# Sample tokens moved out of the main projection into a column-tiled side path, with the SBUF and PSUM tags re-divided to match

A Trainium2 kernel in Tile, reviewed for correctness before it was run.

## The reference

~~~python
import math
import jax, jax.numpy as jnp
from jax import lax
import numpy as np
D_MODEL = 1024
BATCH = 1
SEQ = 1024
DEPTH = 1
DEC_BATCH = 8
DEC_SEQ = 4
PAST_LEN = 8192
PAGE_SIZE = 128
MIX_WIDTH = D_MODEL
A_WIDTH = MIX_WIDTH // 2
B_WIDTH = MIX_WIDTH - A_WIDTH
A_HEAD_DIM = 128
A_KEY_DIM = 128
A_HEADS = A_WIDTH // A_HEAD_DIM
A_QK = A_HEADS * A_KEY_DIM
CONV_WIDTH = 31
CHUNK = 64
EPS = 1e-6
IN_WIDTH = A_QK + A_QK + A_WIDTH + A_WIDTH + 2 * B_WIDTH + B_WIDTH
kernel_name = "hymba_hgrn2_conformer_conv_step"
def rmsnorm(x, g):
    xf = x.astype(jnp.float32)
    y = xf * lax.rsqrt(jnp.mean(xf * xf, axis=-1, keepdims=True) + EPS)
    return (y * g.astype(jnp.float32)).astype(x.dtype)
def layernorm(x, g, b):
    xf = x.astype(jnp.float32)
    mu = jnp.mean(xf, axis=-1, keepdims=True)
    var = jnp.mean(jnp.square(xf - mu), axis=-1, keepdims=True)
    y = (xf - mu) * lax.rsqrt(var + EPS)
    return (y * g.astype(jnp.float32) + b.astype(jnp.float32)).astype(x.dtype)
def hgrn2_chunked(q, k, v, logf, s0):
    n, t, h, dk = q.shape
    dv = v.shape[-1]
    c = math.gcd(t, CHUNK)
    nc = t // c
    def to_chunks(a):
        return a.astype(jnp.float32).reshape(n, nc, c, h, a.shape[-1]).transpose(1, 0, 3, 2, 4)
    qc, kc, vc, gc = to_chunks(q), to_chunks(k), to_chunks(v), to_chunks(logf)
    causal = jnp.tril(jnp.ones((c, c), dtype=bool))[:, :, None]
    def step(s, inp):
        qb, kb, vb, gb = inp
        g = jnp.cumsum(gb, axis=2)
        diff = g[:, :, :, None, :] - g[:, :, None, :, :]
        decay = jnp.exp(jnp.where(causal, diff, -jnp.inf))
        scores = jnp.einsum('nhtd,nhsd,nhtsd->nhts', qb, kb, decay)
        o = (jnp.einsum('nhts,nhsv->nhtv', scores, vb)
             + jnp.einsum('nhtd,nhdv->nhtv', qb * jnp.exp(g), s))
        g_last = g[:, :, -1:, :]
        s_new = (jnp.exp(g_last[:, :, 0, :])[..., None] * s
                 + jnp.einsum('nhsd,nhsv->nhdv', kb * jnp.exp(g_last - g), vb))
        return s_new, o
    s_fin, oc = lax.scan(step, s0.astype(jnp.float32), (qc, kc, vc, gc))
    o = oc.transpose(1, 0, 3, 2, 4).reshape(n, t, h, dv)
    return o, s_fin
def causal_dwconv(u, buf, w, b):
    full = jnp.concatenate([buf.astype(u.dtype), u], axis=1)
    y = lax.conv_general_dilated(full, w.astype(u.dtype)[:, None, :], (1,), 'VALID',
                                 dimension_numbers=('NWC', 'WIO', 'NWC'),
                                 feature_group_count=u.shape[-1])
    return y + b.astype(u.dtype), full[:, -(CONV_WIDTH - 1):]
def mixer_layer(x, s0, conv_buf, norm_g, w_in, lb, a_norm_g, b_glu, conv_w, conv_b, ln_g, ln_b, w_out):
    n, t, _ = x.shape
    h = rmsnorm(x, norm_g)
    proj = h @ w_in.astype(h.dtype)
    s1 = A_QK
    s2 = s1 + A_QK
    s3 = s2 + A_WIDTH
    s4 = s3 + A_WIDTH
    s5 = s4 + 2 * B_WIDTH
    q, fp, i, za, glu, zb = jnp.split(proj, [s1, s2, s3, s4, s5], axis=-1)
    q = jax.nn.silu(q)
    lbf = lb.astype(jnp.float32)
    f = lbf + (1.0 - lbf) * jax.nn.sigmoid(fp.astype(jnp.float32))
    k = 1.0 - f
    logf = jnp.log(f)
    heads = lambda a, d: a.reshape(n, t, A_HEADS, d)
    o_a, s_new = hgrn2_chunked(heads(q, A_KEY_DIM), heads(k, A_KEY_DIM),
                               heads(i, A_HEAD_DIM), heads(logf, A_KEY_DIM), s0)
    o_a = rmsnorm(o_a, a_norm_g).astype(x.dtype).reshape(n, t, A_WIDTH) * jax.nn.silu(za)
    glu = glu + b_glu.astype(glu.dtype)
    u = glu[..., :B_WIDTH] * jax.nn.sigmoid(glu[..., B_WIDTH:])
    cv, buf_new = causal_dwconv(u, conv_buf, conv_w, conv_b)
    o_b = jax.nn.silu(layernorm(cv, ln_g, ln_b)) * jax.nn.silu(zb)
    out = jnp.concatenate([o_a, o_b], axis=-1) @ w_out.astype(x.dtype)
    return x + out, s_new, buf_new
def setup_inputs(seed: int = 0) -> dict:
    key = jax.random.key(seed)
    ks = jax.random.split(key, 16)
    f32 = jnp.float32
    return {
        "x_prompt": jax.random.normal(ks[0], (BATCH, SEQ, D_MODEL), f32),
        "x_sample": jax.random.normal(ks[1], (DEC_BATCH, DEC_SEQ, D_MODEL), f32),
        "state_hgrn": 0.5 * jax.random.normal(ks[2], (DEPTH, DEC_BATCH, A_HEADS, A_KEY_DIM, A_HEAD_DIM), f32),
        "state_conv": 0.5 * jax.random.normal(ks[3], (DEPTH, DEC_BATCH, CONV_WIDTH - 1, B_WIDTH), f32),
        "norm_in_g": 1.0 + 0.05 * jax.random.normal(ks[4], (DEPTH, D_MODEL), f32),
        "w_in": jax.random.normal(ks[5], (DEPTH, D_MODEL, IN_WIDTH), f32) * D_MODEL ** -0.5,
        "lb_logits": 0.5 * jax.random.normal(ks[6], (DEPTH + 1, A_QK), f32),
        "hgrn_norm_g": 1.0 + 0.05 * jax.random.normal(ks[7], (DEPTH, A_HEAD_DIM), f32),
        "b_glu": 0.02 * jax.random.normal(ks[8], (DEPTH, 2 * B_WIDTH), f32),
        "conv_w": jax.random.normal(ks[9], (DEPTH, CONV_WIDTH, B_WIDTH), f32) * CONV_WIDTH ** -0.5,
        "conv_b": 0.02 * jax.random.normal(ks[10], (DEPTH, B_WIDTH), f32),
        "ln_g": 1.0 + 0.05 * jax.random.normal(ks[11], (DEPTH, B_WIDTH), f32),
        "ln_b": 0.02 * jax.random.normal(ks[12], (DEPTH, B_WIDTH), f32),
        "w_out": jax.random.normal(ks[13], (DEPTH, MIX_WIDTH, D_MODEL), f32) * MIX_WIDTH ** -0.5,
        "final_norm_g": 1.0 + 0.05 * jax.random.normal(ks[14], (D_MODEL,), f32),
    }
def reference(x_prompt, x_sample, state_hgrn, state_conv, norm_in_g, w_in, lb_logits, hgrn_norm_g,
              b_glu, conv_w, conv_b, ln_g, ln_b, w_out, final_norm_g):
    lb_all = jnp.cumsum(jax.nn.softmax(lb_logits.astype(jnp.float32), axis=0), axis=0)
    hp, hs = x_prompt, x_sample
    sp_list, cp_list, ss_list, cs_list = [], [], [], []
    for l in range(DEPTH):
        lw = (norm_in_g[l], w_in[l], lb_all[l], hgrn_norm_g[l], b_glu[l], conv_w[l], conv_b[l],
              ln_g[l], ln_b[l], w_out[l])
        s0p = jnp.zeros((hp.shape[0], A_HEADS, A_KEY_DIM, A_HEAD_DIM), jnp.float32)
        c0p = jnp.zeros((hp.shape[0], CONV_WIDTH - 1, B_WIDTH), hp.dtype)
        hp, sp, cp = mixer_layer(hp, s0p, c0p, *lw)
        hs, ss, cs = mixer_layer(hs, state_hgrn[l], state_conv[l], *lw)
        sp_list.append(sp)
        cp_list.append(cp)
        ss_list.append(ss)
        cs_list.append(cs)
    y_prompt = rmsnorm(hp, final_norm_g)
    y_sample = rmsnorm(hs, final_norm_g)
    new_state_hgrn_prompt = jnp.stack(sp_list)
    new_state_conv_prompt = jnp.stack(cp_list)
    new_state_hgrn_sample = jnp.stack(ss_list)
    new_state_conv_sample = jnp.stack(cs_list)
    return (y_prompt, y_sample, new_state_hgrn_prompt, new_state_conv_prompt, new_state_hgrn_sample, new_state_conv_sample)
_drawn_inputs = setup_inputs
def setup_inputs(seed=0):
    import zlib
    import numpy as np
    out = dict(_drawn_inputs(seed))
    spreads = {}
    factors = {'hgrn_norm_g': 2.821, 'b_glu': 2.808, 'conv_b': 5.86, 'ln_g': 4.094, 'ln_b': 8.0}
    for name, (base, spread) in spreads.items():
        noise = np.random.default_rng([zlib.crc32(name.encode()), seed]).standard_normal(out[name].shape)
        drawn = base * np.exp(spread * noise) if base else spread * noise
        out[name] = __import__('jax').numpy.asarray(drawn.astype(out[name].dtype))
    for name, factor in factors.items():
        out[name] = (out[name] * factor).astype(out[name].dtype)
    return out
~~~

## The kernel before

This version passed the check below.

Parts that the change does not touch are left out, as marked.

~~~python
import math
from contextlib import ExitStack
from functools import partial
import concourse.bass as bass
import concourse.tile as tile
from concourse import mybir
from concourse.masks import make_identity
F32 = mybir.dt.float32
BF16 = mybir.dt.bfloat16
F32R = mybir.dt.float32r
U8 = mybir.dt.uint8
I32 = mybir.dt.int32
AF = mybir.ActivationFunctionType
ALU = mybir.AluOpType
AX = mybir.AxisListType
P = 128
D = 1024
SEQ = 1024
NB = 8
NS = 4
ST = NB * NS
TOK = SEQ + ST
MB = 352
KO = 8
H = 4
CW = 31
PAD = CW - 1
UW = PAD + SEQ
UEND = UW + NB * (PAD + NS)
EPS = 1e-6
LB_MIN = 0.02
VPOS = 4
LEAD = 10.0
HU = 3
NWARM = 12
X1 = 2
LHP = 2000
HP = 3000
BQ, BF, BI, BZA, BGA, BGB, BZB = 0, 4, 8, 12, 16, 20, 24
C_HG = 0
C_BGLU = 1
C_CW = 9
C_CB = C_CW + 4 * CW
C_LNG = C_CB + 4
C_LNB = C_LNG + 4
C_LOG = C_LNB + 4
C_END = C_LOG + 8
LEVELS = (64, 32, 16, 8, 4, 2, 1)
NMASK = 2 + len(LEVELS)
class Clock:
    def __init__(self, eng, cost):
        self.eng, self.cost, self.ns = eng, cost, 0.0
    def __getattr__(self, name):
        f = getattr(self.eng, name)
        def g(*a, **k):
            self.ns += self.cost(name, a, k)
            return f(*a, **k)
        return g
def _free(ap):
    n = 1
    for d in ap.shape[1:]:
        n *= d
    return n
def _dve_ns(name, a, k):
    n = _free(a[0])
    return 90 + n / 0.96 * (2 if "scan" in name else 1)
def _pe_ns(name, a, k):
    rhs = k.get("rhs")
    n = _free(a[0])
    if rhs is None:
        return 109
    return max(107, n / 2.4) if rhs.dtype == F32R else max(60, 4 * n / 2.4)
def emit(nc, tc, h, fast, flag_out=None):
    HW = 6 if fast else 5
    with ExitStack() as ctx:
        pool = ctx.enter_context(tc.tile_pool(name="sb%d" % fast, bufs=1))
        psp = ctx.enter_context(
            tc.tile_pool(name="ps%d" % fast, bufs=1, space=bass.MemoryType.PSUM)
        )
        def sb(shape, tag, bufs=1, dt=F32):
            return pool.tile(shape, dt, tag=tag, name=tag, bufs=bufs)
        def big(dt=F32, w=TOK):
            return pool.tile([P, 4, w], dt, tag="big", name="big", bufs=6)
        def bank(tag, bufs):
            return psp.tile([P, 512], F32, tag=tag, name=tag, bufs=bufs)
        def mmbank():
            return bank("mm", 4)
        def aux():
            return bank("aux", 2)
        S = nc.scalar
        V, T = Clock(nc.vector, _dve_ns), Clock(nc.tensor, _pe_ns)
        ident = sb([P, P], "ident")
        make_identity(nc, ident)
        eps = sb([P, 1], "eps")
        nc.vector.memset(eps, EPS)
        avgr = sb([P, P], "avg", dt=F32R)
        avg = avgr.bitcast(F32)
        av = sb([P, P], "st", 5)
        nc.vector.memset(av, 1.0 / P)
        nc.vector.tensor_copy(avgr, av)
        xT = [[big(F32R) for _ in range(2)] for _ in range(2)]
        wih = big(F32R, D).rearrange("p a (b n) -> p (a b) n", n=512)
        wil = []
        gin = sb([P, D], "u", 2)
        vt = sb([P, 8, 512], "vt")
        vs = sb([P, P], "vs")
        xsT = sb([P, KO, ST], "ho", 2)
        X = {"raw": 1, "u": 2, "wh": 2, "qkg": 5}
        XTAG = ("raw", "u", "wh", "wh", "raw", "qkg", "u", "wh", "qkg")
        def load_x(tb):
            n = P if tb < 8 else ST
            xr = sb([P, D], XTAG[tb], X[XTAG[tb]])
            src = h["xp"][tb * P : (tb + 1) * P, :] if tb < 8 else h["xs"]
            nc.sync.dma_start(xr[0:n, :], src)
            return xr, n
        def prep_x(tb, xr, n):
            sq = sb([P, 1], "ss", 4)
            junk = sb([P, D], "hw", HW, BF16)
            S.activation(junk[0:n, :], xr[0:n, :], AF.Square, accum_out=sq[0:n, :])
            S.activation(sq[0:n, :], sq[0:n, :], AF.Ln, bias=eps[0:n, :], scale=1.0 / D)
            S.activation(sq[0:n, :], sq[0:n, :], AF.Exp, scale=-0.5)
            V.scalar_tensor_tensor(
                xr[0:n, :], xr[0:n, :], sq[0:n, :], gin[0:n, :], ALU.mult, ALU.mult
            )
            for hf in range(2):
                tp = aux() if hf else mmbank()
                for k in range(4):
                    ko = hf * 4 + k
                    T.transpose(
                        tp[:, k * n : (k + 1) * n],
                        xr[0:n, ko * P : (ko + 1) * P],
                        ident[0:n, 0:n],
                    )
                src = tp[:, 0 : 4 * n].rearrange("p (k t) -> p k t", t=n)
                hi = xT[0][hf][:, :, tb * P : tb * P + n]
                S.copy(hi, src)
                if tb == 8:
                    S.copy(xsT[:, 4 * hf : 4 * hf + 4, :], src)
                V.tensor_tensor(
                    xT[1][hf][:, :, tb * P : tb * P + n], src, hi.bitcast(F32), ALU.subtract
                )
        def v_block(tb):
            ps = bank(("ops", "ptps")[tb % 2], 1)
            i = 0
            for ko in range(KO):
                for a, b in ((0, 0), (0, 1), (1, 0)):
                    T.matmul(
                        ps,
                        lhsT=xT[a][ko // 4][:, ko % 4, tb * P : (tb + 1) * P],
                        rhs=wih[:, ko, :] if b == 0 else wil[ko // 2][:, ko % 2, :],
                        start=(i == 0),
                        stop=(i == 23),
                    )
                    i += 1
            S.copy(vt[:, tb, :], ps)
        def col_tiles(ps, n, first, last, lhsT, w):
            for j in range(4):
                T.matmul(
                    ps[j * ST : (j + 1) * ST, 0:n],
                    lhsT=lhsT,
                    rhs=w(j),
                    start=first,
                    stop=last,
                    tile_position=(0, j * ST),
                )
        S.preload_act_table_set("natural_log_exp_and_others")
        warm = mmbank()
        for _ in range(NWARM):
            T.matmul(warm[:, 0:P], lhsT=avg, rhs=avg, start=True, stop=True)
        xs = {0: load_x(0)}
        nc.sync.dma_start(gin, h["gin"].partition_broadcast(P))
        wrs = []
        for j in range(4):
            wr = sb([P, 2, 512], "wraw" if j < 2 else "wl", 2)
            nc.sync.dma_start(wr, h["wi"][:, 2 * j : 2 * j + 2, :])
            wrs.append(wr)
            if j == X1:
                xs[1] = load_x(1)
        xs[8] = load_x(8)
        prep_x(0, *xs[0])
        for j in range(4):
            dst = wih[:, 2 * j : 2 * j + 2, :]
            S.copy(dst, wrs[j])
            wil.append(sb([P, 2, 512], "qkg", 5, F32R))
            V.tensor_tensor(wil[j], wrs[j], dst.bitcast(F32), ALU.subtract)
            if j == X1:
                prep_x(1, *xs[1])
        prep_x(8, *xs[8])
        vps = mmbank()
        for j in range(4):
            for k in range(2):
                ko = 2 * j + k
                col_tiles(
                    vps,
                    P,
                    ko == 0,
                    ko == KO - 1,
                    xsT[:, ko, :],
                    lambda q: wrs[j][:, k, q * P : (q + 1) * P],
                )
        S.copy(vs, vps[:, 0:P])
        for tb in range(2, 8):
            prep_x(tb, *load_x(tb))
        cols = sb([P, C_END], "cols")
        nc.sync.dma_start(cols, h["cols"])
        nmask = 1 if fast else NMASK
        masks = sb([P, nmask, P], "masks", dt=U8)
        smask = sb([P, nmask, ST], "smask", dt=U8)
        for m0 in range(0, nmask, 5):
            m1 = min(nmask, m0 + 5)
            mr = sb([P, 5, P], "raw", 1, I32)
            nc.sync.dma_start(mr[:, 0 : m1 - m0, :], h["masks"][:, m0:m1, :])
# ... lines 213 to 222 left out
        nc.gpsimd.memset(rsts, 1.0)
        nc.gpsimd.memset(rsts.rearrange("p (c t) -> p c t", t=NS)[:, :, 0:1], 0.0)
        pts = [sb([P, 2, P], "pt%d" % i) for i in range(2)]
        for t in pts:
            nc.gpsimd.memset(t, 0.0)
        qzs = [sb([P, NB * (ST + NS)], "qz%d" % i) for i in range(1)]
        for t in qzs:
            nc.gpsimd.memset(t, 0.0)
        bones = sb([P, P], "bones")
        nc.sync.dma_start(bones, h["bones"])
        ptss = sb([P, ST], "pts")
        nc.gpsimd.memset(ptss, 0.0)
        lb = sb([P, 4], "lb")
        omlb = sb([P, 4], "omlb")
        nomlb = sb([P, 4], "nomlb")
        l0 = cols[:, C_LOG : C_LOG + 4]
        l1 = cols[:, C_LOG + 4 : C_LOG + 8]
        lt = sb([P, 12], "lt")
        V.tensor_tensor(lt[:, 0:4], l0, l1, ALU.max)
        V.tensor_tensor(lt[:, 4:8], l0, lt[:, 0:4], ALU.subtract)
        V.tensor_tensor(lt[:, 8:12], l1, lt[:, 0:4], ALU.subtract)
        S.activation(lt[:, 4:12], lt[:, 4:12], AF.Exp)
        V.tensor_tensor(lt[:, 0:4], lt[:, 4:8], lt[:, 8:12], ALU.add)
        V.reciprocal(lt[:, 0:4], lt[:, 0:4])
        V.tensor_tensor(lb, lt[:, 4:8], lt[:, 0:4], ALU.mult)
        V.tensor_scalar(omlb, lb, -1.0, 1.0, ALU.mult, ALU.add)
        V.tensor_scalar(nomlb, lb, -1.0, None, ALU.add)
        wsum = sb([P, 60], "wsum")
        cb2 = sb([P, 4], "cb2")
        wv4 = cols[:, C_CW : C_CW + 4 * CW].rearrange("p (c j) -> p c j", j=CW)
        V.tensor_tensor(
            wsum.rearrange("p (c j) -> p c j", j=15), wv4[:, :, 0:30:2], wv4[:, :, 1:30:2], ALU.add
        )
        V.tensor_tensor(
            cb2, cols[:, C_CB : C_CB + 4], cols[:, C_CB : C_CB + 4], ALU.add
        )
        def load_w(blk):
            with tc.high_priority(HP):
                wr = sb([P, KO, P], "wraw", 2)
                nc.sync.dma_start(wr, h["win"][blk])
                hi = sb([P, KO, P], "wh", 2, F32R)
                lo = sb([P, KO, P], "wl", 2, F32R)
                S.copy(hi, wr)
                V.tensor_tensor(lo, wr, hi.bitcast(F32), ALU.subtract)
            return hi, lo
        def after(ins, prev):
            tc.add_manual_dep(
                getattr(ins, "ins", ins),
                getattr(prev, "ins", prev).name,
                mybir.DependencyInfo(mybir.DependencyClass.NoSync, mybir.DependencyReason.DATA),
                reason="activation table sets in batches",
            )
        def lnexp_after(prev):
            after(S.preload_act_table_set("natural_log_exp_and_others"), prev)
        bg = []
        hq = []
        hdone = set()
        def step(q):
            while q:
                try:
                    next(q[0])
                    return
                except StopIteration:
                    q.pop(0)
        def drain(n=1):
            for _ in range(n):
                step(bg)
        def pump():
            for _ in range(HU):
                step(hq)
            while bg and V.ns < T.ns + LEAD * 1000:
                step(bg)
        def project(w, evac, ndrain, nbs=(2, 0, 1), more=()):
            pss = []
            for nb in range(3):
                ps = mmbank()
                i = 0
                for ko in range(KO):
                    for a, b in ((0, 0), (0, 1), (1, 0)):
                        T.matmul(
                            ps[:, 0:MB],
                            lhsT=w[b][:, ko, :],
                            rhs=xT[a][ko // 4][:, ko % 4, nb * MB : (nb + 1) * MB],
                            start=(i == 0),
                            stop=(i == 23),
                        )
                        i += 1
                pss.append(ps)
                if nb < 2 and ndrain:
                    pump()
            with tc.high_priority(HP):
                last = None
                for nb in nbs:
                    for ins in evac(nb, pss[nb][:, 0:MB]):
                        if last is not None:
                            after(ins, last)
                        last = ins
                for f in more:
                    ins = f()
                    after(ins, last)
                    last = ins
                if last is not None:
                    lnexp_after(last)
            if ndrain:
                pump()
        def act_into(dst, func, bias=0.0):
            def f(nb, ps):
                return [S.activation(dst[:, nb * MB : (nb + 1) * MB], ps, func, bias=bias)]
            return f
        cv = big()
        late = {}
        def hgrn(hd, q, k, g):
            vcols = slice(hd * P, (hd + 1) * P)
            rows = slice(hd * ST, (hd + 1) * ST)
            ptps = late["ptps"]
            st = None
            for hf in range(2):
                c0 = hf * 512
                gv = g[:, c0 : c0 + 512]
                qv = q[:, c0 : c0 + 512]
                kv = k[:, c0 : c0 + 512]
                def hw():
                    return sb([P, 512], "hw", HW)
                def rel(blk, idx, src=gv, n=512, mk=hw):
                    d = mk()
                    v = src.rearrange("p (c t) -> p c t", t=blk)
                    V.tensor_tensor(
                        d.rearrange("p (c t) -> p c t", t=blk),
                        v,
                        v[:, :, idx : idx + 1].to_broadcast([P, n // blk, blk]),
                        ALU.subtract,
                    )
                    return d
                def level(hs, src=gv, n=512, mk=hw, qq=qv, kk=kv):
                    blk = 2 * hs
                    d = rel(blk, hs - 1, src, n, mk)
                    d3 = d.rearrange("p (c t) -> p c t", t=blk)
                    q3 = qq.rearrange("p (c t) -> p c t", t=blk)
# ... lines 361 to 366 left out
                    return d
                def base(blk, idx, src=gv, n=512, mk=hw, qq=qv, kk=kv):
                    d = rel(blk, idx, src, n, mk)
                    kb = mk()
                    S.activation(kb, d, AF.Exp, scale=-1.0)
# ... lines 372 to 374 left out
                    return d, kb
                def masked(dst, src, m):
                    V.copy_predicated(dst, m, src)
                eg = sb([P, 4], "eg", 2)
                S.activation(eg, gv.rearrange("p (c t) -> p c t", t=P)[:, :, P - 1], AF.Exp)
                ki = hw()
                for c in range(4):
                    S.activation(
                        ki[:, c * P : (c + 1) * P],
                        gv[:, c * P : (c + 1) * P],
                        AF.Exp,
                        bias=gv[:, (c + 1) * P - 1 : (c + 1) * P],
                        scale=-1.0,
                    )
                V.tensor_tensor(ki, ki, kv, ALU.mult)
                kps = aux()
                for c in range(4):
                    T.transpose(kps[:, c * P : (c + 1) * P], ki[:, c * P : (c + 1) * P], ident)
                kT = sb([P, 512], "ho", 2)
                S.copy(kT, kps)
                yield
                dps = aux()
                for c in range(4):
                    T.matmul(
                        dps[:, c * P : (c + 1) * P],
                        lhsT=kT[:, c * P : (c + 1) * P],
                        rhs=vt[:, hf * 4 + c, vcols],
                        start=True,
                        stop=True,
                    )
                sts = []
                for c in range(4):
                    sts.append(st)
                    ns = sb([P, P], "st", 5)
                    dp = dps[:, c * P : (c + 1) * P]
                    if st is None:
                        V.tensor_copy(ns, dp)
                    else:
                        V.scalar_tensor_tensor(
                            ns, st, eg[:, c : c + 1], dp, ALU.mult, ALU.add
# ... lines 415 to 587 left out
            for hb in range(2):
# ... lines 589 to 595 left out
                dps = aux()
                T.matmul(dps, lhsT=kT, rhs=vm, start=True, stop=True)
                for b in range(4):
                    bb = hb * 4 + b
# ... lines 600 to 608 left out
            yield
            yield from head_norm(hd, SEQ, ST, ops)
            hdone.add(hd)
        def head_norm(hd, c0, n, ops):
            lo = sb([P, 512], "ho", 2, F32R)
            hi = sb([P, 512], "ho", 2, F32R)
            r = late["mixa"][:, hd, c0 : c0 + n]
            S.activation(hi[:, 0:n], ops[:, 0:n], AF.Square)
            S.activation(r, ops[:, 0:n], AF.Square)
            V.tensor_tensor(lo[:, 0:n], r, hi[:, 0:n].bitcast(F32), ALU.subtract)
            ms = aux()
            mean(ms[:, 0:n], hi[:, 0:n], lo[:, 0:n])
            S.activation(r, ms[:, 0:n], AF.Ln, bias=eps)
            S.activation(r, r, AF.Exp, scale=-0.5)
            V.scalar_tensor_tensor(
# ... lines 624 to 626 left out
        def conv(c, u):
            y = cv[:, c, 0:SEQ]
            def tap(j):
                return cols[:, C_CW + c * CW + j : C_CW + c * CW + j + 1]
            us = u[:, UW:UEND].rearrange("p (b t) -> p b t", t=PAD + NS)
            wv = cols[:, C_CW + c * CW : C_CW + (c + 1) * CW]
            ys = cv[:, c, SEQ:TOK].rearrange("p (b t) -> p t b", t=NS)
            for t2 in range(0, NS, 2):
                pr = sb([P, 2, NB, CW], "cq", 2)
                for t in range(2):
                    V.tensor_tensor(
                        pr[:, t],
                        us[:, :, t2 + t : t2 + t + CW],
                        wv.unsqueeze(1).to_broadcast([P, NB, CW]),
                        ALU.mult,
                    )
                V.tensor_reduce(ys[:, t2 : t2 + 2], pr, axis=AX.X, op=ALU.add)
            V.tensor_scalar(
                cv[:, c, SEQ:TOK], cv[:, c, SEQ:TOK], cols[:, C_CB + c : C_CB + c + 1], None, ALU.add
            )
            yield
# ... lines 648 to 653 left out
            cb = cols[:, C_CB + c : C_CB + c + 1]
            S.activation(q0, uo[:, 15:527], AF.Identity, bias=cb, scale=tap(30))
            S.activation(q1, ue[:, 15:527], AF.Copy, scale=tap(29))
            yield
            for i in range(14, -1, -1):
                lo = 15 - i
                for acc, src, w in (
                    (q0[:, lo:], uo[:, 15 : 527 - lo], tap(2 * i)),
                    (q1[:, lo - 1 :], ue[:, 15 : 527 - lo + 1], tap(2 * i + 1)),
                ):
                    if i == 14 and acc.shape[-1] == 512:
                        continue
                    V.scalar_tensor_tensor(acc, src, w, acc, ALU.mult, ALU.add)
                    yield
            V.tensor_tensor(sm, ue[:, 15:527], sm, ALU.add)
            S.activation(r, sm, AF.Identity, bias=cb2[:, c : c + 1], scale=tap(30))
            V.tensor_tensor(r, r, q0, ALU.subtract)
            yield
            V.tensor_tensor(r[:, 1:], r[:, 1:], q1[:, 0:511], ALU.subtract)
            V.tensor_tensor(q0, q0, q1, ALU.add)
            yield
            for i in range(14, -1, -1):
                lo = 15 - i
                w2 = wsum[:, c * 15 + i : c * 15 + i + 1]
                V.scalar_tensor_tensor(
                    r[:, lo:], sm[:, 0 : 512 - lo], w2, r[:, lo:], ALU.mult, ALU.add
                )
                yield
        def glu_evac(u, func, bias):
            us = u[:, UW:UEND].rearrange("p (b t) -> p b t", t=PAD + NS)
            def f(nb, ps):
                n = min(MB, SEQ - nb * MB)
                parts = [(u[:, PAD + nb * MB : PAD + nb * MB + n], ps[:, 0:n])]
                if n < MB:
                    parts.append((us[:, :, PAD:], ps[:, n:MB].rearrange("p (b t) -> p b t", t=NS)))
                out = []
                for dst, src in parts:
                    if func is not None:
                        out.append(S.activation(dst, src, func, bias=bias))
                    else:
                        V.scalar_tensor_tensor(dst, src, bias, dst, ALU.add, ALU.mult)
                return out
            return f
        order = []
        ORD = "gb0 ga0 gb1 ga1 f0 q0 f1 q1 gb2 ga2 f2 q2 gb3 ga3 f3 q3"
        order = [(t[:-1], int(t[-1])) for t in ORD.split()]
        order += [("za", c) for c in range(4)] + [("zb", c) for c in range(4)]
        base_of = {"gb": BGB, "ga": BGA, "f": BF, "q": BQ, "za": BZA, "zb": BZB}
        ws = [load_w(base_of[order[0][0]] + order[0][1])]
        cur = {}
        def silu_tile():
            return sb([P, TOK], "qkg", 5)
        ln_state = {"done": []}
        def mean(ps, hi, lo):
            T.matmul(ps, lhsT=avgr, rhs=hi, start=True, stop=False)
            T.matmul(ps, lhsT=avgr, rhs=lo, start=False, stop=True)
        def ln_pre():
            s = sb([P, TOK], "qkg", 5)
            V.tensor_tensor(s, cv[:, 0, :], cv[:, 1, :], ALU.add)
            V.tensor_tensor(s, s, cv[:, 2, :], ALU.add)
            ln_state["s"] = s
        zb = []
        def ln_main():
            s = ln_state["s"]
            for nb in range(3):
                cs = slice(nb * MB, (nb + 1) * MB)
                with tc.high_priority(LHP):
                    V.tensor_tensor(s[:, cs], s[:, cs], cv[:, 3, cs], ALU.add)
                    mp = bank("ptps", 1)
                    hi, lo = (sb([P, MB], "cq", 2, F32R) for _ in range(2))
                    S.activation(hi, s[:, cs], AF.Copy, scale=0.25)
                    V.scalar_tensor_tensor(
                        lo, s[:, cs], 0.25, hi.bitcast(F32), ALU.mult, ALU.subtract
                    )
                    mean(mp[:, 0:MB], hi, lo)
                    V.tensor_tensor(
                        cv[:, :, cs],
                        cv[:, :, cs],
                        mp[:, 0:MB].unsqueeze(1).to_broadcast([P, 4, MB]),
                        ALU.subtract,
                    )
                    sq = sb([P, 4, MB], "u", 2)
                    S.activation(sq, cv[:, :, cs], AF.Square, scale=0.5)
                    V.tensor_tensor(sq[:, 0:2], sq[:, 0:2], sq[:, 2:4], ALU.add)
                    V.tensor_tensor(sq[:, 0], sq[:, 0], sq[:, 1], ALU.add)
                    vp = aux()
                    hi, lo = (sb([P, MB], "cq", 2, F32R) for _ in range(2))
                    S.copy(hi, sq[:, 0])
                    V.tensor_tensor(lo, sq[:, 0], hi.bitcast(F32), ALU.subtract)
                    mean(vp[:, 0:MB], hi, lo)
                    r = sq[:, 1]
                    S.activation(r, vp[:, 0:MB], AF.Ln, bias=eps)
                    S.activation(r, r, AF.Exp, scale=-0.5)
                    V.tensor_tensor(
                        cv[:, :, cs],
                        cv[:, :, cs],
                        r.unsqueeze(1).to_broadcast([P, 4, MB]),
                        ALU.mult,
                    )
                ln_state["done"].append(nb)
                yield
        def ln_silu(c, nb):
            cs = slice(nb * MB, (nb + 1) * MB)
            return S.activation(
                cv[:, c, cs],
                cv[:, c, cs],
                AF.Silu,
                bias=cols[:, C_LNB + c : C_LNB + c + 1],
                scale=cols[:, C_LNG + c : C_LNG + c + 1],
            )
        def ln_gate(nb, cs=range(4)):
            ts = slice(nb * MB, (nb + 1) * MB)
            for c in cs:
                V.tensor_tensor(cv[:, c, ts], cv[:, c, ts], zb[c][:, ts], ALU.mult)
        for i, (kind, c) in enumerate(order):
            if i == VPOS:
                t0 = T.ns
                for tb in range(8):
                    v_block(tb)
                T.ns = t0
                ptps = bank("ptps", 1)
                V.memset(ptps, 0.0)
                late["ptps"] = ptps
                mixa = late["mixa"] = big()
            if i + 1 < len(order):
                ws.append(load_w(base_of[order[i + 1][0]] + order[i + 1][1]))
            w = ws.pop(0)
            nd = 1
            if kind == "gb":
                u = sb([P, 4 * MB], "u", 2)
                nc.gpsimd.memset(u[:, 0:PAD], 0.0)
                nc.sync.dma_start(
                    u[:, UW:UEND].rearrange("p (b t) -> p b t", t=PAD + NS)[:, :, 0:PAD], h["sc"][c]
                )
                cur["u"] = u
                project(
                    w, glu_evac(u, AF.Sigmoid, cols[:, C_BGLU + 4 + c : C_BGLU + 5 + c]), nd
                )
            elif kind == "ga":
                u = cur["u"]
                project(w, glu_evac(u, None, cols[:, C_BGLU + c : C_BGLU + c + 1]), nd)
                nc.sync.dma_start(h["o_cp"][c], u[:, SEQ:UW])
                nc.sync.dma_start(
                    h["o_cs"][c],
                    u[:, UW:UEND].rearrange("p (b t) -> p b t", t=PAD + NS)[:, :, NS:],
                )
                bg.append(conv(c, u))
                if c == 3:
                    def lnp():
                        ln_pre()
                        yield
                    bg.insert(len(bg) - 1, lnp())
                    bg.append(ln_main())
            elif kind == "f":
                kt = sb([P, TOK], "qkg", 5)
                g = sb([P, TOK], "qkg", 5)
                project(w, act_into(kt, AF.Sigmoid), nd)
                S.activation(g, kt, AF.Ln, bias=lb[:, c : c + 1], scale=omlb[:, c : c + 1])
                S.activation(
                    kt, kt, AF.Identity, bias=omlb[:, c : c + 1], scale=nomlb[:, c : c + 1]
                )
                for hf in range(4):
                    gs = g[:, hf * 256 : hf * 256 + 256]
                    V.tensor_tensor_scan(gs, rst, gs, 0.0, ALU.mult, ALU.add)
                gs = g[:, SEQ:TOK]
                V.tensor_tensor_scan(gs, rsts, gs, 0.0, ALU.mult, ALU.add)
                cur["kt"], cur["g"] = kt, g
            elif kind == "q":
                q = sb([P, TOK], "qkg", 5)
                project(w, act_into(q, AF.Silu), nd)
                hq.append(hgrn(c, q, cur["kt"], cur["g"]))
            elif kind == "za":
                z = silu_tile()
                project(w, act_into(z, AF.Silu), nd)
                while c not in hdone:
                    step(hq)
                V.tensor_tensor(mixa[:, c, :], mixa[:, c, :], z, ALU.mult)
            else:
                z = silu_tile()
                zb.append(z)
                if c == 2:
                    while not ln_state["done"]:
                        step(bg)
                    n0 = len(ln_state["done"])
                    project(
                        w,
                        act_into(z, AF.Silu),
                        nd,
                        more=[partial(ln_silu, j, nb) for nb in range(n0) for j in range(4)],
                    )
                    for nb in range(n0):
                        ln_gate(nb, range(3))
                elif c == 3:
                    drain(1000)
                    project(
                        w,
                        act_into(z, AF.Silu),
                        0,
                        (0, 1, 2),
                        more=[partial(ln_silu, j, nb) for nb in range(n0, 3) for j in range(4)],
                    )
                    for nb in range(3):
                        ln_gate(nb, range(3, 4) if nb < n0 else range(4))
                else:
                    project(w, act_into(z, AF.Silu), nd)
            if kind == "ga" and c == 0:
                V.ns = T.ns
        if flag_out is not None:
            lmin = sb([P, 1], "lmin")
            V.tensor_reduce(lmin, lb, axis=AX.X, op=ALU.min)
            fp = aux()
            T.matmul(fp[0:1, 0:P], lhsT=lmin, rhs=ident, start=True, stop=True)
            fm = sb([1, 1], "fm")
            V.tensor_reduce(fm, fp[0:1, 0:P], axis=AX.X, op=ALU.min)
            V.tensor_scalar(flag_out, fm, LB_MIN, None, ALU.is_lt)
        wo = []
        hi0 = pool.tile([P, 4, D], F32R, tag="vt", name="vt", bufs=1)
        hi1 = lo1 = None
        for ko in range(KO):
            tag, bufs = ("raw", 1) if ko % 3 == 2 else ("wraw", 2)
            wr = sb([P, D], tag, bufs)
            nc.sync.dma_start(wr, h["wo"][:, ko, :])
            if ko < 4:
                hi = hi0[:, ko, :]
                los = [
                    sb([P, 512], *(("hw", HW) if ko < 3 else ("cq", 2)), F32R)
                    for _ in range(2 if fast or ko != 2 else 1)
                ]
                if len(los) < 2:
                    los.append(sb([P, 512], "qkg", 5, F32R))
            else:
                if ko == 4:
                    hi1 = big(F32R, D)
                    lo1 = big(F32R, D)
                hi = hi1[:, ko - 4, :]
                los = [lo1[:, ko - 4, 0:512], lo1[:, ko - 4, 512:D]]
            S.copy(hi, wr)
            if ko < 4:
                for j in range(2):
                    js = slice(512 * j, 512 * j + 512)
                    V.tensor_tensor(los[j], wr[:, js], hi[:, js].bitcast(F32), ALU.subtract)
            else:
                V.tensor_tensor(lo1[:, ko - 4, :], wr, hi.bitcast(F32), ALU.subtract)
            wo.append((hi, los))
        gfin = sb([P, D], "qkg", 5)
        nc.sync.dma_start(gfin, h["gfin"].partition_broadcast(P))
# ... lines 900 to 903 left out
        def sample_out():
            ops_s = bank("ops", 1)
            for ko in range(KO):
                hi, los = wo[ko]
                m = (mixa if ko < 4 else cv)[:, ko % 4, SEQ:TOK]
                parts = (
                    lambda q: hi.bitcast(F32)[:, q * 256 : (q + 1) * 256],
                    lambda q: los[q // 2].bitcast(F32)[:, q % 2 * 256 : q % 2 * 256 + 256],
                )
                for i, w in enumerate(parts):
                    col_tiles(ops_s, 256, ko == 0 and i == 0, ko == KO - 1 and i == 1, m, w)
            ys = sb([P, 256], "ho", 2)
            nc.sync.dma_start(ys, h["xs4"])
            gs = sb([P, 256], "rst")
            nc.sync.dma_start(gs, h["gfin4"])
            V.tensor_tensor(ys, ops_s[:, 0:256], ys, ALU.add)
            sq = sb([P, 1], "ss", 4)
            junk = sb([P, 512], "ho", 2)
            S.activation(junk[:, 0:256], ys, AF.Square, accum_out=sq)
            sp = aux()
            T.matmul(sp[:, 0:1], lhsT=bones, rhs=sq, start=True, stop=True)
            sq = sb([P, 1], "ss", 4)
            v0 = sb([P, 1], "ss", 4)
# ... lines 927 to 931 left out
            nc.sync.dma_start(h["o_ys"], ys)
        def split_mix(tb):
            ts = slice(tb * P, (tb + 1) * P)
            hi = sb([P, KO, P], "wh", 2, F32R)
            lo = sb([P, KO, P], "wl", 2, F32R)
            for gi, m in enumerate((mixa, cv)):
                hv = hi[:, 4 * gi : 4 * gi + 4, :]
                S.copy(hv, m[:, :, ts])
                V.tensor_tensor(
                    lo[:, 4 * gi : 4 * gi + 4, :], m[:, :, ts], hv.bitcast(F32), ALU.subtract
                )
            return hi, lo
        def out_mm(ps, mix, half, ko):
            hi, lo = mix
            whi, wlo = wo[ko]
# ... lines 947 to 957 left out
        xres = {}
        def finish(tb, pss):
            if tb % 4 == 0:
                xres["t"] = big(w=D)
# ... lines 962 to 1004 left out
def program(nc, tc, h, fallback=True):
    with tc.tile_pool(name="flag", bufs=1) as fp:
        flag = fp.tile([1, 1], I32, name="flag")
# ... lines 1008 to 1012 left out
def _layout(i):
# ... lines 1014 to 1030 left out
    smask = np.tile(smask, (4, 1, 1))
# ... lines 1032 to 1065 left out
_OUT = {
# ... lines 1067 to 1073 left out
def kernel(**inputs):
# ... lines 1075 to 1080 left out
    for name, a in arrays.items():
        h[name] = nc.dram_tensor(
            name, a.shape, mybir.dt.from_np(a.dtype), kind="ExternalInput"
        ).ap()
    for name, shape in _OUT.items():
        h[name] = nc.dram_tensor(name, shape, F32, kind="ExternalOutput").ap()
# ... lines 1087 to 1099 left out
~~~

## The change

The input projection used to run three 352-column passes over prompt and sample tokens together. Now the prompt runs as two full 512-column F32R passes. The 32 sample tokens go through short plain-fp32 matmuls with `xsT` stationary and the raw weights moving, packed over the four column tiles; a final matmul against `bones` adds the four partial sums and transposes them to feature-major. The transposed activations shrink to `SEQ` columns under their own tag `xt`, one `mm` bank becomes `smp`, and the PE cost model gains a per-matmul overhead.

~~~diff
--- before.py
+++ after.py
@@ -20,8 +20,9 @@
 NS = 4
 ST = NB * NS
 TOK = SEQ + ST
 MB = 352
+TB = 512
 KO = 8
 H = 4
 CW = 31
 PAD = CW - 1
@@ -68,9 +69,9 @@
     rhs = k.get("rhs")
     n = _free(a[0])
     if rhs is None:
         return 109
-    return max(107, n / 2.4) if rhs.dtype == F32R else max(60, 4 * n / 2.4)
+    return max(107, n / 2.4 + 13) if rhs.dtype == F32R else max(60, 4 * n / 2.4 + 10)
 def emit(nc, tc, h, fast, flag_out=None):
     HW = 6 if fast else 5
     with ExitStack() as ctx:
         pool = ctx.enter_context(tc.tile_pool(name="sb%d" % fast, bufs=1))
@@ -78,14 +79,16 @@
             tc.tile_pool(name="ps%d" % fast, bufs=1, space=bass.MemoryType.PSUM)
         )
         def sb(shape, tag, bufs=1, dt=F32):
             return pool.tile(shape, dt, tag=tag, name=tag, bufs=bufs)
-        def big(dt=F32, w=TOK):
-            return pool.tile([P, 4, w], dt, tag="big", name="big", bufs=6)
+        def big(dt=F32, w=TOK, tag="big"):
+            return pool.tile([P, 4, w], dt, tag=tag, name=tag, bufs={"big": 2, "xt": 4}[tag])
         def bank(tag, bufs):
             return psp.tile([P, 512], F32, tag=tag, name=tag, bufs=bufs)
         def mmbank():
-            return bank("mm", 4)
+            return bank("mm", 3)
+        def smpbank():
+            return bank("smp", 1)
         def aux():
             return bank("aux", 2)
         S = nc.scalar
         V, T = Clock(nc.vector, _dve_ns), Clock(nc.tensor, _pe_ns)
@@ -97,15 +100,18 @@
         avg = avgr.bitcast(F32)
         av = sb([P, P], "st", 5)
         nc.vector.memset(av, 1.0 / P)
         nc.vector.tensor_copy(avgr, av)
-        xT = [[big(F32R) for _ in range(2)] for _ in range(2)]
+        xT = [
+            [big(F32R, SEQ, "xt") for _ in range(2)]
+            for _ in range(2)
+        ]
         wih = big(F32R, D).rearrange("p a (b n) -> p (a b) n", n=512)
         wil = []
         gin = sb([P, D], "u", 2)
         vt = sb([P, 8, 512], "vt")
         vs = sb([P, P], "vs")
-        xsT = sb([P, KO, ST], "ho", 2)
+        xsT = sb([P, KO, ST], "xsT")
         X = {"raw": 1, "u": 2, "wh": 2, "qkg": 5}
         XTAG = ("raw", "u", "wh", "wh", "raw", "qkg", "u", "wh", "qkg")
         def load_x(tb):
             n = P if tb < 8 else ST
@@ -131,12 +137,13 @@
                         xr[0:n, ko * P : (ko + 1) * P],
                         ident[0:n, 0:n],
                     )
                 src = tp[:, 0 : 4 * n].rearrange("p (k t) -> p k t", t=n)
+                if tb == 8:
+                    S.copy(xsT[:, 4 * hf : 4 * hf + 4, :], src)
+                    continue
                 hi = xT[0][hf][:, :, tb * P : tb * P + n]
                 S.copy(hi, src)
-                if tb == 8:
-                    S.copy(xsT[:, 4 * hf : 4 * hf + 4, :], src)
                 V.tensor_tensor(
                     xT[1][hf][:, :, tb * P : tb * P + n], src, hi.bitcast(F32), ALU.subtract
                 )
         def v_block(tb):
@@ -263,9 +270,9 @@
                 hi = sb([P, KO, P], "wh", 2, F32R)
                 lo = sb([P, KO, P], "wl", 2, F32R)
                 S.copy(hi, wr)
                 V.tensor_tensor(lo, wr, hi.bitcast(F32), ALU.subtract)
-            return hi, lo
+            return hi, lo, wr
         def after(ins, prev):
             tc.add_manual_dep(
                 getattr(ins, "ins", ins),
                 getattr(prev, "ins", prev).name,
@@ -291,30 +298,49 @@
             for _ in range(HU):
                 step(hq)
             while bg and V.ns < T.ns + LEAD * 1000:
                 step(bg)
-        def project(w, evac, ndrain, nbs=(2, 0, 1), more=()):
+        def project(w, evac, ndrain, more=()):
             pss = []
-            for nb in range(3):
+            smp = smpbank()
+            for nb in range(2):
                 ps = mmbank()
                 i = 0
                 for ko in range(KO):
                     for a, b in ((0, 0), (0, 1), (1, 0)):
                         T.matmul(
-                            ps[:, 0:MB],
+                            ps,
                             lhsT=w[b][:, ko, :],
-                            rhs=xT[a][ko // 4][:, ko % 4, nb * MB : (nb + 1) * MB],
+                            rhs=xT[a][ko // 4][:, ko % 4, nb * TB : (nb + 1) * TB],
                             start=(i == 0),
                             stop=(i == 23),
                         )
                         i += 1
+                    if nb == 1 and ko == 3:
+                        T.matmul(
+                            smp[:, P : P + ST], lhsT=sps, rhs=bones[:, 0:ST], start=True, stop=True
+                        )
                 pss.append(ps)
-                if nb < 2 and ndrain:
-                    pump()
+                if nb == 0:
+                    for ko in range(KO):
+                        j = ko % 4
+                        T.matmul(
+                            smp[j * ST : (j + 1) * ST, 0:P],
+                            lhsT=xsT[:, ko, :],
+                            rhs=w[2][:, ko, :],
+                            start=(ko < 4),
+                            stop=(ko >= 4),
+                            tile_position=(0, j * ST),
+                        )
+                    sps = sb([P, P], "sps", 2)
+                    S.copy(sps, smp[:, 0:P])
+                    if ndrain:
+                        pump()
+            pss.append(smp[:, P : P + ST])
             with tc.high_priority(HP):
                 last = None
-                for nb in nbs:
-                    for ins in evac(nb, pss[nb][:, 0:MB]):
+                for nb in range(3):
+                    for ins in evac(nb, pss[nb]):
                         if last is not None:
                             after(ins, last)
                         last = ins
                 for f in more:
@@ -326,9 +352,11 @@
             if ndrain:
                 pump()
         def act_into(dst, func, bias=0.0):
             def f(nb, ps):
-                return [S.activation(dst[:, nb * MB : (nb + 1) * MB], ps, func, bias=bias)]
+                return [
+                    S.activation(dst[:, nb * TB : min(TOK, (nb + 1) * TB)], ps, func, bias=bias)
+                ]
             return f
         cv = big()
         late = {}
         def hgrn(hd, q, k, g):
@@ -681,12 +709,12 @@
                 yield
         def glu_evac(u, func, bias):
             us = u[:, UW:UEND].rearrange("p (b t) -> p b t", t=PAD + NS)
             def f(nb, ps):
-                n = min(MB, SEQ - nb * MB)
-                parts = [(u[:, PAD + nb * MB : PAD + nb * MB + n], ps[:, 0:n])]
-                if n < MB:
-                    parts.append((us[:, :, PAD:], ps[:, n:MB].rearrange("p (b t) -> p b t", t=NS)))
+                if nb < 2:
+                    parts = [(u[:, PAD + nb * TB : PAD + (nb + 1) * TB], ps)]
+                else:
+                    parts = [(us[:, :, PAD:], ps.rearrange("p (b t) -> p b t", t=NS))]
                 out = []
                 for dst, src in parts:
                     if func is not None:
                         out.append(S.activation(dst, src, func, bias=bias))
@@ -848,9 +876,8 @@
                     project(
                         w,
                         act_into(z, AF.Silu),
                         0,
-                        (0, 1, 2),
                         more=[partial(ln_silu, j, nb) for nb in range(n0, 3) for j in range(4)],
                     )
                     for nb in range(3):
                         ln_gate(nb, range(3, 4) if nb < n0 else range(4))
~~~

## The check

The check is the build for the chip, then a run in the instruction-level simulator with its race detector on. The run must end, and the outputs must be finite and agree with the reference within bounds. The ways it can end:

A. it passes
B. a data race: two accesses to the same memory (SBUF, PSUM or DRAM) that nothing orders, a PSUM bank conflict among them
C. a semaphore race: a wait that different increments can meet, or an increment or clear that is not ordered with a wait and can change what the wait sees
D. deadlock or hang: instructions wait on each other for ever, whether the build finds the cycle, the simulator stops, or the run times out
E. NaN or inf turns up in an output or on the way
F. wrong values: finite, but they differ from the reference by more than the check allows
G. a read of memory that was never written or still holds another tile's data, or an access out of bounds
H. the build refuses the kernel: no space, an operand or instruction that the hardware rules do not allow, or a check of the builder such as low-precision accumulation
I. the chip stops the program with an error

## The review, before the run

**Slots of tag `big` (least trust).** Before, `big` had six slots. The four `xT` tiles, `wih` and `cv` filled them. `mixa` followed `wih`, and `hi1`, `lo1` and the `xres["t"]` tiles of `finish` took over the `xT` slots after the last projection.

Now `bufs={"big": 2, "xt": 4}[tag]`, and only `xT` passes `"xt"`. The later calls `hi1 = big(F32R, D)`, `lo1 = big(F32R, D)` and `xres["t"] = big(w=D)` are untouched, so they still ask for `big`.

Counting the two slots over time:
- `wih` and `cv` hold them first.
- `wih` ends with `v_block`, and `mixa` takes its slot.
- At `ko == 4` of the output-weight loop, `S.copy(hi, wr)` is the first write of `hi1`. `cv` and `mixa` hold both slots, and both are still to be read.

Can either be released first?
- `cv` is the stationary operand of `sample_out` for `ko >= 4`. The moving operand of those matmuls is `hi1`/`lo1`, so the release of `cv` waits directly on `hi1`.
- `mixa` is read by `split_mix(tb)` for every prompt block. Its results use `wh` and `wl`, two slots each. The third block therefore needs an earlier block's `out_mm` finished, and that reads `wo[4..7]`, which are `hi1` and `lo1`.

Both paths return to `hi1`. `lo1` and `xres` would want further slots after that. The four `xt` slots sit idle by then, but no later tile uses that tag. This is a slot cycle that the scheduler should report at build, in either value of `fast`.

**SBUF space.** The old `big` took 6 × 16,896 = 101,376 bytes per partition. The new total is 2 × 16,896 + 4 × 16,384 = 99,328, plus 1,024 for `xsT` and 1,024 for two `sps`: again 101,376. It fits.

**PSUM space.** The tags are mm 3, smp 1, aux 2, ops 1 and ptps 1, which makes eight banks as before. One projection holds two `mm` banks. The next can start on the third and waits for an evacuation.

**Accumulation in `smp`.** `ko` and `ko + 4` share quadrant `j`, with `start=(ko < 4)`. The Trainium skill's PSUM page says a first matmul clears written-bits for its bank in the quadrants it writes, so the four groups do not disturb each other. The later `smp[:, P : P + ST]` matmul clears bits only after the partial sums are complete. It reads `sps`, so it follows the copy, and its columns are disjoint.

**`smp` reuse.** There is one slot. The next projection's matmuls wait for `evac(2)`, which depends on nothing in that later projection. Tile generates those waits.

**`wr` lifetime.** `load_w` now returns `wr`, which lives until the sample matmuls. The current and next weights are live together, and `wraw` has two slots.

**`xsT`.** It leaves the rotating `ho` tag for its own, which it needs because every projection reads it. Block 8 writes both halves before `continue`.

**Shapes.** `act_into` writes 0:512, 512:1024 and 1024:1056. `glu_evac` fills the same prompt range and the eight 4-token sample slots. `xT` is read only up to 1024 in the visible code. `sps` is assigned in pass 0 before its use in pass 1.

**Numerics.** The sample path is plain fp32, so it loses nothing. `bones` must be an unscaled tiled identity; its definition is omitted, but its use in `sample_out` to sum the four column groups fits. A hidden scale would give wrong values.

**Ordering.** Evacuation order changes from (2, 0, 1) to (0, 1, 2). The `after` chain stays linear. The cost change shifts how much background work each `pump` traces, which is a smaller slot risk.

Chances: A 3%, B 0.5%, C 0.5%, D 91%, E 0.5%, F 2%, G 0.5%, H 1.5%, I 0.5%.

Forecast: D.

## The result

The version deadlocked.

~~~text
DeadlockException: Deadlock detected!
Tile raw_3861 (needed by I-3862, InstDMACopy from kernel.py::902) is waiting for a slot of tag 'raw' (without tag= or offset=, a tile's tag is its name) of pool 'sb1' (bufs=1); all of that tag's slots are held by raw_3380.
Tile ptps_2891 (needed by I-2896, InstMatmult from kernel.py::58) is waiting for a slot of tag 'ptps' (without tag= or offset=, a tile's tag is its name) of pool 'ps1' (bufs=1); all of that tag's slots are held by ptps_967.
Tile hw_3247 (needed by I-3248, InstActivation from kernel.py::399) is waiting for a slot of tag 'hw' (without tag= or offset=, a tile's tag is its name) of pool 'sb1' (bufs=6); all of that tag's slots are held by hw_2958, hw_3086, hw_3177, hw_3233, hw_3239, hw_3245.
Tile qkg_3535 (needed by I-3598, InstActivation from kernel.py::357) is waiting for a slot of tag 'qkg' (without tag= or offset=, a tile's tag is its name) of pool 'sb1' (bufs=5); all of that tag's slots are held by qkg_2543, qkg_2544, qkg_2630, qkg_2765, qkg_3450.
Tile wraw_3675 (needed by I-3676, InstDMACopy from kernel.py::269) is waiting for a slot of tag 'wraw' (without tag= or offset=, a tile's tag is its name) of pool 'sb1' (bufs=2); all of that tag's slots are held by wraw_3529, wraw_3602.
Tile smp_3609 (needed by I-3635, InstMatmult from kernel.py::58) is waiting for a slot of tag 'smp' (without tag= or offset=, a tile's tag is its name) of pool 'ps1' (bufs=1); all of that tag's slots are held by smp_3536.
Tile mm_3645 (needed by I-3646, InstMatmult from kernel.py::58) is waiting for a slot of tag 'mm' (without tag= or offset=, a tile's tag is its name) of pool 'ps1' (bufs=3); all of that tag's slots are held by mm_3537, mm_3572, mm_3610.
If the tiles on a line above must be live at the same time, raise bufs= for their tag or give some of them another tag.
  line 1114, in kernel: with tile.TileContext(nc, schedule_with_timeline_sim=True) as tc:
~~~

## The repair

A later version passed the same check. Against the failing version:

~~~diff
--- before.py
+++ after.py
@@ -279,31 +279,33 @@
                 mybir.DependencyInfo(mybir.DependencyClass.NoSync, mybir.DependencyReason.DATA),
                 reason="activation table sets in batches",
             )
         def lnexp_after(prev):
             after(S.preload_act_table_set("natural_log_exp_and_others"), prev)
         bg = []
         hq = []
         hdone = set()
         def step(q):
-            while q:
+            while q and not (q[0] is late.get("ln") and len(hdone) < H):
                 try:
                     next(q[0])
                     return
                 except StopIteration:
                     q.pop(0)
         def drain(n=1):
             for _ in range(n):
                 step(bg)
         def pump():
             for _ in range(HU):
                 step(hq)
             while bg and V.ns < T.ns + LEAD * 1000:
+                if bg[0] is late.get("ln") and len(hdone) < H:
+                    break
                 step(bg)
         def project(w, evac, ndrain, more=()):
             pss = []
             smp = smpbank()
             for nb in range(2):
                 ps = mmbank()
                 i = 0
                 for ko in range(KO):
                     for a, b in ((0, 0), (0, 1), (1, 0)):
@@ -313,18 +315,20 @@
                             rhs=xT[a][ko // 4][:, ko % 4, nb * TB : (nb + 1) * TB],
                             start=(i == 0),
                             stop=(i == 23),
                         )
                         i += 1
                     if nb == 1 and ko == 3:
                         T.matmul(
                             smp[:, P : P + ST], lhsT=sps, rhs=bones[:, 0:ST], start=True, stop=True
                         )
+                        if ndrain:
+                            pump()
                 pss.append(ps)
                 if nb == 0:
                     for ko in range(KO):
                         j = ko % 4
                         T.matmul(
                             smp[j * ST : (j + 1) * ST, 0:P],
                             lhsT=xsT[:, ko, :],
                             rhs=w[2][:, ko, :],
                             start=(ko < 4),
@@ -825,19 +829,20 @@
                     h["o_cs"][c],
                     u[:, UW:UEND].rearrange("p (b t) -> p b t", t=PAD + NS)[:, :, NS:],
                 )
                 bg.append(conv(c, u))
                 if c == 3:
                     def lnp():
                         ln_pre()
                         yield
                     bg.insert(len(bg) - 1, lnp())
-                    bg.append(ln_main())
+                    late["ln"] = ln_main()
+                    bg.append(late["ln"])
             elif kind == "f":
                 kt = sb([P, TOK], "qkg", 5)
                 g = sb([P, TOK], "qkg", 5)
                 project(w, act_into(kt, AF.Sigmoid), nd)
                 S.activation(g, kt, AF.Ln, bias=lb[:, c : c + 1], scale=omlb[:, c : c + 1])
                 S.activation(
                     kt, kt, AF.Identity, bias=omlb[:, c : c + 1], scale=nomlb[:, c : c + 1]
                 )
                 for hf in range(4):
@@ -904,20 +909,20 @@
                 hi = hi0[:, ko, :]
                 los = [
                     sb([P, 512], *(("hw", HW) if ko < 3 else ("cq", 2)), F32R)
                     for _ in range(2 if fast or ko != 2 else 1)
                 ]
                 if len(los) < 2:
                     los.append(sb([P, 512], "qkg", 5, F32R))
             else:
                 if ko == 4:
-                    hi1 = big(F32R, D)
-                    lo1 = big(F32R, D)
+                    hi1 = big(F32R, D, "xt")
+                    lo1 = big(F32R, D, "xt")
                 hi = hi1[:, ko - 4, :]
                 los = [lo1[:, ko - 4, 0:512], lo1[:, ko - 4, 512:D]]
             S.copy(hi, wr)
             if ko < 4:
                 for j in range(2):
                     js = slice(512 * j, 512 * j + 512)
                     V.tensor_tensor(los[j], wr[:, js], hi[:, js].bitcast(F32), ALU.subtract)
             else:
                 V.tensor_tensor(lo1[:, ko - 4, :], wr, hi.bitcast(F32), ALU.subtract)
@@ -979,19 +984,19 @@
                     ps,
                     lhsT=a[:, ko, :],
                     rhs=w,
                     start=(ko == 0 and j == 0),
                     stop=(ko == KO - 1 and j == 2),
                 )
         xres = {}
         def finish(tb, pss):
             if tb % 4 == 0:
-                xres["t"] = big(w=D)
+                xres["t"] = big(w=D, tag="xt")
                 nc.sync.dma_start(
                     xres["t"], h["xp"][tb * P : (tb + 4) * P, :].rearrange("(b p) d -> p b d", p=P)
                 )
             xr = xres["t"][:, tb % 4, :]
             y = sb([P, D], "qkg", 5)
             sqs = sb([P, 2], "ss2", 4)
             sq = sb([P, 1], "ss", 4)
             v0 = sb([P, 1], "ss", 4)
             for half in range(2):
@@ -1007,19 +1012,19 @@
             newton(sq, v0)
             for half in range(2):
                 hs = slice(half * 512, half * 512 + 512)
                 if half == 0:
                     S.activation(y[:, hs], y[:, hs], AF.Copy, scale=sq)
                 else:
                     V.tensor_scalar(y[:, hs], y[:, hs], sq, None, ALU.mult)
                 nc.sync.dma_start(h["o_yp"][tb * P : (tb + 1) * P, hs], y[:, hs])
         mixes = [split_mix(0), split_mix(1)]
-        pss = [[mmbank(), mmbank()] for _ in range(2)]
+        pss = [[mmbank(), mmbank()], [mmbank(), smpbank()]]
         for kos in (range(4), range(4, KO)):
             for tb in range(2):
                 for half in range(2):
                     for ko in kos:
                         out_mm(pss[tb][half], mixes[tb], half, ko)
         for tb in range(2):
             finish(tb, pss[tb])
         sample_out()
         for tb in range(2, 8):
~~~

## Which parts matter

Each of these was run through the same check:

- the repair without its part at lines 322 to 322 (from `pss.append(ps)`) of the failing version: passed the check
- only the part of the repair at lines 913 to 914 (from `hi1 = big(F32R, D)`) of the failing version: deadlocked ("DeadlockException: Deadlock detected! / Tile big_4007 (needed by I-4008, InstDMACopy from kernel.py::989) is waiting for a slot of tag 'big' (without tag= or offset=, a tile's tag is its name) of pool 'sb1' (bufs=2); all of that tag's slots are held by big_395, big_969. / Tile raw_3861 (needed by I-3862, InstDMACopy from kernel.py::902) is waiting for a slot of tag 'raw' (without tag= or offset=, a tile's tag is its name) of pool 'sb1' (bufs=1); all of that tag's slots are held by raw_3380.")
- only the part of the repair at lines 988 to 1016 (from `xres["t"] = big(w=D)`) of the failing version: deadlocked ("DeadlockException: Deadlock detected! / Tile xt_4007 (needed by I-4008, InstDMACopy from kernel.py::989) is waiting for a slot of tag 'xt' (without tag= or offset=, a tile's tag is its name) of pool 'sb1' (bufs=4); all of that tag's slots are held by xt_76, xt_77, xt_78, xt_79. / Tile raw_3861 (needed by I-3862, InstDMACopy from kernel.py::902) is waiting for a slot of tag 'raw' (without tag= or offset=, a tile's tag is its name) of pool 'sb1' (bufs=1); all of that tag's slots are held by raw_3380.")
- the repair without its part at lines 913 to 914 (from `hi1 = big(F32R, D)`) of the failing version: deadlocked ("DeadlockException: Deadlock detected! / Tile wh_4136 (needed by I-4138, InstTensorCopy from kernel.py::971) is waiting for a slot of tag 'wh' (without tag= or offset=, a tile's tag is its name) of pool 'sb1' (bufs=2); all of that tag's slots are held by wh_3895, wh_3901. / Tile wraw_3889 (needed by I-3890, InstDMACopy from kernel.py::907) is waiting for a slot of tag 'wraw' (without tag= or offset=, a tile's tag is its name) of pool 'sb1' (bufs=2); all of that tag's slots are held by wraw_3875, wraw_3885.")
- the repair without its part at lines 988 to 1016 (from `xres["t"] = big(w=D)`) of the failing version: deadlocked ("DeadlockException: Deadlock detected! / Tile big_4007 (needed by I-4008, InstDMACopy from kernel.py::994) is waiting for a slot of tag 'big' (without tag= or offset=, a tile's tag is its name) of pool 'sb1' (bufs=2); all of that tag's slots are held by big_395, big_969. / Tile mm_3910 (needed by I-3947, InstMatmult from kernel.py::58) is waiting for a slot of tag 'mm' (without tag= or offset=, a tile's tag is its name) of pool 'ps1' (bufs=3); all of that tag's slots are held by mm_3907, mm_3908, mm_3909.")
- only the part of the repair at lines 288 to 288 (from `while q:`) of the failing version: deadlocked, as before

## Why

The version has at least two slot cycles. The printed message shows the first, on PSUM tag `ptps` (one slot).

**The `ptps` cycle.** In code order:

1. At `i == VPOS`, `ptps = bank("ptps", 1)` is created and stored as `late["ptps"]`. This is ptps_967: the memset is 968 and `mixa` is big_969, a name a part run prints. Every `hgrn` head takes it up.
2. `pump` then starts `ln_main`. Its first `mp = bank("ptps", 1)` is ptps_2891. Counting on, the `hi` and `lo` tiles are 2892 and 2893, the activation 2894, the vector op 2895, and the first matmul of `mean` is I-2896, as printed.
3. More head steps follow. hw_3247 is `kb` in `base` (line 399), so head work was traced after `ln_main` had begun.

ptps_2891 needs the slot of ptps_967, which is freed only after its last user. The message shows it still held. That fits later head steps using it, though those lines are left out.

Those heads need `aux` tiles. The same `ln_main` trip holds `vp = aux()`, whose data depend on `mp`. Tiles of a tag are first written in code order, so later head `aux` tiles queue behind `vp`. This link is inferred; no `aux` line is printed. The `hw`, `qkg`, `smp`, `mm` and `wraw` lines fit a pile-up behind it.

**Why the change exposed it.** A projection had three `pump()` calls, so up to 9 head steps at `HU = 3`; now it has two, so up to 6. Its modelled PE time rose from 72 × 146.7 = 10,560 ns to 48 × 226.3 + 8 × 223.3 + 63.3 ≈ 12,714 ns. That is the budget `bg` may follow. Heads slowed, background sped up, and `ln_main` overtook the heads. The old order was not printed, so that it was safe is inferred from the pass; and the evidence does not split the blame between the two.

**The `big` cycle.** `big` fell from six slots to two, held late on by `cv` (big_395) and `mixa` (big_969), while `hi1`, `lo1` and `xres["t"]` still asked for it. The failing message has no `big` line. The leave-out runs prove the fault:

- Without the `hi1`/`lo1` move, wh_4136 waits at the `S.copy` of `split_mix`, and wraw_3889 waits on wraw_3875 and wraw_3885. Counting on from raw_3861 (`ko == 2`), these are the loads of `ko` 7, 4 and 6. The `ko == 4` load is read by the copy into `hi1`.
- Without the `xres` part, big_4007 waits on big_395 and big_969.

**The repair.** Three places act together: `late["ln"] = ln_main()`, the test in `step`, and the break in `pump`. They hold `ln_main` back until `len(hdone)` reaches `H`, so every head user of ptps_967 precedes `mp` in code. With them in place, no printed message has a `ptps` or raw_3861 line. This cures the order. The `step` test alone deadlocked as before, but it is inert there because `late["ln"]` is never set. The three places without the tag moves: not run.

Moving `hi1`/`lo1` and `xres["t"]` to `"xt"` gives four tiles the four slots that `xT` leaves after the projections. Each move alone still deadlocked, and the repair without either deadlocked. Both parts are needed.

The added `pump()` is not needed: the repair without it passed. Alone as a cure: not run.

The `smpbank()` in `pss` was run only together with the `xres` part. There mm_3910 waits on three `mm` tiles, but a stuck `finish` could explain that. Whether three `mm` banks alone would deadlock is not settled. What holds raw_3380 lies in lines left out.

## On a chip

No program reaches a chip: the scheduler finds the slot cycle while the kernel is built and raises `DeadlockException`. This rests on the tool message; nothing shown says what a forced schedule would do.

## The review in hindsight

The letter was right, and so was the deciding step: `big` has two slots, `cv` and `mixa` hold them, and `hi1`, `lo1` and `xres["t"]` still ask for it. The leave-out runs confirm both halves, down to the third `split_mix` block waiting for `wh`.

The cycle the tool printed first is another one, on `ptps`. The review passed over it: "The cost change shifts how much background work each `pump` traces, which is a smaller slot risk." It named the risk but did not work out the order of head and background work. The diff gave reason to: `if nb < 2 and ndrain:` gave two inner pumps and the new branch gives one, so head steps per projection fall from at most 9 to at most 6 while the modelled PE time rises by about a fifth. The visible `mp = bank("ptps", 1)` in `ln_main`, beside `ptps = late["ptps"]` in `hgrn`, showed that `mp` cannot get its bank before the last head user of `ptps`; as both generators also take `aux` tiles, tracing `ln_main` before the last head ends was an order to check.

The PSUM count looked only at the projections' use of `mm`. The four `mm` banks of `pss` are in lines left out, so no blame attaches there.

## What to carry to other kernels

When a tag's slot count is cut, list every later request for that tag, including code the diff does not touch, and check that, where all its slots are held, at least one holder can be released before the new tile is written. When generators are interleaved by a cost model or by a count of pump calls, a change to either can reorder the traced code, so check again every tag that two generators share, one-slot tags first. A deadlock message may show only the first cycle; after curing it, count the other cut tags as well.
